# A change to a kernel

A Trainium2 kernel in raw Bass. Each change is traced through the code before it is run; then its result is given, and at the end why.

## The inputs

From the reference program:

~~~python
D_MODEL = 1024
BATCH = 1
SEQ = 256
DEPTH = 4
CTX_LEN = 256
GRID_W = 64
N_MIXERS = 3
EPS = 1e-6
NA_HEADS = 16
NA_HEAD_DIM = D_MODEL // NA_HEADS
NA_KH = 8
NA_KW = 16
NA_SCALE = NA_HEAD_DIM ** -0.5
RET_HEADS = 4
RET_QK_DIM = D_MODEL // RET_HEADS
RET_V_DIM = 2 * D_MODEL // RET_HEADS
RET_CHUNK = 128
ROPE_BASE = 10000.0
CONV_WIDTH = 31
FFN_HIDDEN = 2816
FFN_CONV_WIDTH = 3
N_NA_LAYERS = (DEPTH + 2) // 3
N_RET_LAYERS = (DEPTH + 1) // 3
N_CONV_LAYERS = DEPTH // 3
kernel_name = 'hybrid_na_retnet_conformer_dit'
F32 = jnp.float32
_drawn_inputs = setup_inputs
def setup_inputs(seed: int = 0) -> dict:
    key = jax.random.key(seed)
    ks = iter(jax.random.split(key, 48))
    D = D_MODEL
    def nrm(shape, scale):
        return jax.random.normal(next(ks), shape, F32) * scale
    base_logit = jnp.log(jnp.power(2.0, 5.0 + jnp.arange(RET_HEADS, dtype=F32)) - 1.0)
    return {
        'x': nrm((BATCH, SEQ, D), 1.0),
        'c': nrm((BATCH, D), 1.0),
        'ctx': nrm((BATCH, CTX_LEN, D), 1.0),
        'c_ctx': nrm((D,), 1.0),
        'ada_w': nrm((DEPTH, D, 6 * D), D ** -0.5),
        'ada_b': nrm((DEPTH, 6 * D), 0.02),
        'norm_mix': 1.0 + nrm((DEPTH, D), 0.1),
        'norm_ffn': 1.0 + nrm((DEPTH, D), 0.1),
        'na_w_qkv': nrm((N_NA_LAYERS, D, 3 * D), D ** -0.5),
        'na_w_o': nrm((N_NA_LAYERS, D, D), D ** -0.5),
        'na_q_gain': 1.0 + nrm((N_NA_LAYERS, NA_HEAD_DIM), 0.1),
        'na_k_gain': 1.0 + nrm((N_NA_LAYERS, NA_HEAD_DIM), 0.1),
        'na_rpb': nrm((N_NA_LAYERS, NA_HEADS, 2 * NA_KH - 1, 2 * NA_KW - 1), 0.1),
        'ret_w_q': nrm((N_RET_LAYERS, D, RET_HEADS * RET_QK_DIM), D ** -0.5),
        'ret_w_k': nrm((N_RET_LAYERS, D, RET_HEADS * RET_QK_DIM), D ** -0.5),
        'ret_w_v': nrm((N_RET_LAYERS, D, RET_HEADS * RET_V_DIM), D ** -0.5),
        'ret_w_g': nrm((N_RET_LAYERS, D, RET_HEADS * RET_V_DIM), D ** -0.5),
        'ret_w_o': nrm((N_RET_LAYERS, RET_HEADS * RET_V_DIM, D), (RET_HEADS * RET_V_DIM) ** -0.5),
        'ret_gn_gain': 1.0 + nrm((N_RET_LAYERS, RET_HEADS * RET_V_DIM), 0.1),
        'ret_decay_logit': base_logit + nrm((N_RET_LAYERS, 2, RET_HEADS), 0.1),
        'cv_w_pw1': nrm((N_CONV_LAYERS, D, 2 * D), D ** -0.5),
        'cv_b_pw1': nrm((N_CONV_LAYERS, 2 * D), 0.02),
        'cv_w_dw': nrm((N_CONV_LAYERS, CONV_WIDTH, D), CONV_WIDTH ** -0.5),
        'cv_b_dw': nrm((N_CONV_LAYERS, D), 0.02),
        'cv_ln_g': 1.0 + nrm((N_CONV_LAYERS, D), 0.1),
        'cv_ln_b': nrm((N_CONV_LAYERS, D), 0.02),
        'cv_w_pw2': nrm((N_CONV_LAYERS, D, D), D ** -0.5),
        'cv_b_pw2': nrm((N_CONV_LAYERS, D), 0.02),
        'ffn_w_up': nrm((DEPTH, D, 2 * FFN_HIDDEN), D ** -0.5),
        'ffn_w_dw': nrm((DEPTH, FFN_CONV_WIDTH, FFN_HIDDEN), FFN_CONV_WIDTH ** -0.5),
        'ffn_b_dw': nrm((DEPTH, FFN_HIDDEN), 0.02),
        'ffn_w_down': nrm((DEPTH, FFN_HIDDEN, D), FFN_HIDDEN ** -0.5),
    }
def setup_inputs(seed=0):
    import zlib
    import numpy as np
    out = dict(_drawn_inputs(seed))
    spreads = {}
    factors = {'na_q_gain': 4.091,
     'na_k_gain': 4.361,
     'na_rpb': 8.0,
     'cv_b_pw1': 8.0,
     'cv_b_dw': 8.0,
     'cv_ln_b': 8.0,
     'cv_b_pw2': 6.909,
     'ffn_b_dw': 3.375}
    for name, (base, spread) in spreads.items():
        noise = np.random.default_rng([zlib.crc32(name.encode()), seed]).standard_normal(out[name].shape)
        drawn = base * np.exp(spread * noise) if base else spread * noise
        out[name] = __import__('jax').numpy.asarray(drawn.astype(out[name].dtype))
    for name, factor in factors.items():
        out[name] = (out[name] * factor).astype(out[name].dtype)
    return out
~~~

## The kernel

This version passes the check below. Parts that the changes do not touch are left out, as marked.

~~~python
from contextlib import ExitStack
import numpy as np
import concourse.bass as bass
from concourse import mybir
F32 = mybir.dt.float32
F32R = mybir.dt.float32r
ALU = mybir.AluOpType
ACT = mybir.ActivationFunctionType
AX = mybir.AxisListType.X
P = 128
D = 1024
C = D // P
CTX = 256
SEQ = 256
T = CTX + SEQ
TB = T // P
# ... lines 17 to 20 left out
CT = slice(0, CTX)
XT = slice(CTX, T)
# ... lines 23 to 41 left out
FC = FFN_H // P
DOWN = (8, 8, 6)
SLOTS = 4
# ... lines 45 to 49 left out
FIRST_BANKS = (5, 6, 6, 4)
ADA_QK = 4
ADA_FIRST = ADA_START + ADA_QK
# ... lines 53 to 63 stand in the diff
FAR = 1e30
class Step:
    def __init__(self, first, per=0, i=0):
        self.first, self.per, self.i = first, per, i
        self.slot = first % SLOTS
        self.n = first + per * i
        self.lap = first // SLOTS + (per // SLOTS) * i
    def ahead(self, k):
        return Step(self.first + k, self.per, self.i)
def plan():
    group, tile, ready, cond = 0, 0, 0, 0
    layers = []
    for layer in range(DEPTH):
        p = {"mix": group, "mix_tile": tile, "mix_ready": ready}
        ready += 2 * C
        if layer % 3 == 0:
# ... lines 80 to 83 left out
            group, tile = p["o"] + 8, tile + 32
        elif layer % 3 == 1:
# ... lines 86 to 88 left out
            group, tile = p["o"] + 16, tile + 56
        else:
# ... lines 91 to 93 left out
            group, tile = p["o"] + 8, tile + 24
# ... lines 95 to 106 left out
        group, tile = p["down"] + C * len(DOWN), tile + 2 * FC + C
# ... lines 108 to 110 left out
class Heads:
    def __init__(self, layer):
        self.last = layer == DEPTH - 1
        self.blocks = (2, 3) if self.last else (0, 1, 2, 3)
        self.units = [(i, par, b) for i in range(C) for b in self.blocks for par in range(2)]
        self.n = len(self.units)
# ... lines 117 to 129 stand in the diff
        return sum(b < 2 for _, _, b in self.units[:n + 1])
def bodies(engine, count, unroll=False):
    if unroll:
        yield from range(count)
    else:
        with engine.Fori(0, count) as i:
            yield i
# ... lines 137 to 141 left out
def build(nc, x, ada, weights, ada_in, ada_bias, gain, na_gain, rpb, na_mask, rope, decay, dist, gn_gain,
# ... lines 143 to 145 left out
    with ctx:
        def sb(name, shape, dt=F32):
            return ctx.enter_context(nc.sbuf_tensor(name, shape, dt))
        def sem(name):
            return ctx.enter_context(nc.semaphore(name))
        X = sb("X", [P, C, T])
        Hhi = sb("Hhi", [P, C, T], F32R)
        Hlo = sb("Hlo", [P, C, T], F32R)
        Whi = sb("Whi", [P, SLOTS, GROUP], F32R)
        with nc.sbuf_tensor("raw", [P, SLOTS, GROUP], F32) as raw:
            pass
        Wlo = sb("Wlo", [P, SLOTS, GROUP], F32R)
        with nc.sbuf_tensor("scores_lo", [P, 6, T], F32R) as scores_lo:
            pass
        hb = sb("hb", [P, 2, T])
# ... lines 161 to 192 left out
        def region(*tensors):
            with ExitStack() as stack:
                return [stack.enter_context(nc.sbuf_tensor(n, s, dt)) for n, s, dt in tensors]
# ... lines 196 to 198 left out
        ada_raw, = region(("ada_raw", [P, 16, GROUP], F32))
        Ghi, Glo = region(("Ghi", [P, FC, T], F32R), ("Glo", [P, FC, T], F32R))
        _, first_squares = region(("first_skip", [P, 16 * GROUP], F32), ("first_squares", [P, C, T], F32))
        rows = hb[:, 0, :]
        cfull = hb[:, 1, 0:2 * C].rearrange("p (c s) -> p c s", s=2)
        _, ada_ring = region(("ada_skip", [P, MIXER], F32), ("ada_ring", [P, 4, GROUP], F32))
# ... lines 205 to 210 stand in the diff
        rel = rel_flat[:, CTX:].rearrange("p (h a k) -> p h a k", h=NA_HEADS, a=6)
        _, narrow_pT = region(
            ("narrow_skip", [P, 2 * C * T + TB * D + CTX + NA_HEADS * 6 * GRID_W + 2 * TB * CTX], F32),
            ("narrow_pT", [P, 2, 2, CTX], F32))
        _, rel_in = region(("na_qk", [P, 2 * C * T], F32), ("rel_in", [P, NA_HEADS // 2 * 6, GRID_W], F32))
        _, na_sq, na_root = region(("na_skip", [P, 2 * C * T + TB * D + CTX + NA_HEADS * 6 * GRID_W], F32),
# ... lines 217 to 230 left out
        U, Uhi, Ulo, odd, Wc, glu_s, Dhi, Dlo, w_hi, w_lo, one_d, pooled, products = region(
            ("U", [P, 2, 2, CTX + 2 * CONV_PAD], F32), ("Uhi", [P, 2, 2, CTX + 2 * CONV_PAD], F32R),
            ("Ulo", [P, 2, 2, CTX + 2 * CONV_PAD], F32R), ("odd", [P, 2, T], F32), ("Wc", [P, C, T], F32),
            ("glu_s", [P, 2, T], F32), ("Dhi", [P, 2, PE_TAPS, P], F32R), ("Dlo", [P, 2, PE_TAPS, P], F32R),
            ("w_hi", [P, C, PE_TAPS], F32R), ("w_lo", [P, C, PE_TAPS], F32R), ("one_d", [P, P], F32),
            ("pooled", [P, 2, T], F32), ("products", [P, PRODUCTS, T], F32))
        bank = [ctx.enter_context(nc.psum_tensor(f"bank{b}", [P, 512], F32)) for b in range(8)]
        first_ada = [sem(f"first_ada{s}") for s in range(16)]
# ... lines 239 to 244 stand in the diff
        cond_weighed = sem("cond_weighed")
        cond_scaled = sem("cond_scaled")
        cond_summed = sem("cond_summed")
# ... lines 248 to 253 left out
        lo_split = sem("lo_split")
        weights_used = sem("weights_used")
        tile_free = sem("tile_free")
# ... lines 257 to 280 left out
        h_ready = sem("h_ready")
# ... lines 282 to 350 left out
        FREE0 = 4
# ... lines 352 to 396 left out
        def _(sp):
# ... lines 398 to 418 left out
            for layer, p in enumerate(layers):
# ... lines 420 to 423 left out
                done = SLOTS * (ADA_QK - 1) if layer == 0 else 0
# ... lines 425 to 432 left out
        def _(pool):
# ... lines 434 to 456 left out
            def pairs_staged(layer):
# ... lines 458 to 462 left out
                for half in range(2):
                    if half:
                        pool.wait_ge(rel_ready, 2 * j + 1)
                    for par in range(2):
                        for a in range(6):
                            at = (j * NA_HEADS + some * half) * RPB_H * RPB_W + (a + 5 - par) * RPB_W - 48
                            src = bass.AP(rpb.tensor, at, [[1, GRID_W], [RPB_H * RPB_W, some], [1, GRID_W]])
                            dst = rel_in[:, :, :].rearrange("p (h a) k -> p h a k", a=6)
# ... lines 471 to 502 left out
                    out_tile = p["mix_tile"] + 24
# ... lines 504 to 520 left out
                    out_tile = p["mix_tile"] + 48
# ... lines 522 to 542 left out
                    out_tile = p["mix_tile"] + 16
# ... lines 544 to 551 left out
        def _(pe):
            t = nc.tensor
            def idle_products(count, b=7):
                for n in range(count):
                    t.transpose(bank[b][:, 0:P], ident[:, :], ident[:, :])
# ... lines 557 to 560 left out
            def three_moving(dst, st, w, hi, lo, start, stop):
                t.matmul(dst, hi, Whi[:, st.slot, w], start=start, stop=False)
                t.matmul(dst, lo, Whi[:, st.slot, w], start=False, stop=False)
                return t.matmul(dst, hi, Wlo[:, st.slot, w], start=False, stop=stop)
            def tile(index, static, groups, hi, lo, tok, ready=None):
                pe.wait_ge(tile_free, index + 1)
                dst, k, count = bank[static % 4], 0, sum(n for _, n in groups)
                for st, n in groups:
                    pe.wait_ge(lo_split, st.n + 1)
                    for q in range(n):
                        if ready:
                            pe.wait_ge(ready[0], ready[1] + k + 1)
                        last = three(dst[:, tok], st, slice(P * q, P * q + P), hi[:, k, tok], lo[:, k, tok],
                                     k == 0, k == count - 1)
                        k += 1
                    last.then_inc(weights_used, 1)
# ... lines 577 to 614 left out
            def last_halves(index, tiles, groups, hi, lo, r):
                for m in tiles:
                    pe.wait_ge(tile_free, index + m + 1)
                    k, count = 0, sum(n for _, n in groups[m])
                    for st, n in groups[m]:
                        pe.wait_ge(lo_split, st.n + 1)
                        for q in range(n):
                            last = three(bank[m][:, CT], st, slice(P * q, P * q + P), hi[:, k, CT], lo[:, k, CT],
                                         k == 0, k == count - 1)
                            k += 1
                    last.then_inc(ctx_made, 1)
                done = 0
                for m in tiles:
                    k = 0
                    for st, n in groups[m]:
                        for q in range(n):
                            if done == 5:
                                norm_sum(r, CT)
                            if done == 10:
                                norm_spread(r, CT)
                            last = three(bank[9 - m][:, XT], st, slice(P * q, P * q + P), hi[:, k, XT],
                                         lo[:, k, XT], k == 0, k == count - 1)
                            k, done = k + 1, done + 1
                        last.then_inc(weights_used, 1)
# ... lines 639 to 652 left out
            def norm_sum(r, tok):
                pe.wait_ge(sum_step, sum_first(r + 1) - (2 if tok == CT and HALVED[r] == 2 else 0))
# ... lines 655 to 663 left out
            def first_norm_sum():
                for n, (done, c) in enumerate(((first_added, 3), (first_added_too, 7))):
                    pe.wait_ge(done, 3)
# ... lines 667 to 680 left out
            def first_tile(step, m, chunks):
                pe.wait_ge(lo_split, step.n + 1)
                for k in chunks:
                    pe.wait_ge(h_ready, 2 * k + 2)
                    last = three(bank[m][:, :], step, slice(P * k, P * k + P), Hhi[:, k, :], Hlo[:, k, :],
                                 k == 0, k == C - 1)
                    if k == C - 1:
                        last.then_inc(weights_used, 1)
            def first_tiles(p, steps):
                pe.wait_ge(tile_free, p["mix_tile"] + 4)
# ... lines 691 to 709 left out
            def tokens_major(first, count, tile0):
                for i, peeled_off in peeled(pe, count // 2):
                    for y in range(2):
                        for b in range(TB):
                            if not peeled_off:
                                pe.wait_ge(tile_free, tile0 + b + 1 + TB * (y - 1) + 2 * TB * i)
                            elif V_BANKS[y][b] < 4:
                                pe.wait_ge(tile_free, tile0 + V_BANKS[y][b] + 1)
                        for quarter in range(4):
                            st = Step(first + 4 * y + quarter, 8, i)
                            pe.wait_ge(lo_split, st.n + 1)
                            for q in range(2):
                                k = 2 * quarter + q
                                for b in range(TB):
                                    tk = slice(P * b, P * b + P)
# ... lines 725 to 730 stand in the diff
                qk0 = 2 * C * j
                def head_sum(k_static, k, tok):
                    pe.wait_ge(qk_squared, qk0 + k + 1)
                    t.matmul(bank[4 + k_static % 2][:, tok], one_head[:, :], na_sq[:, k_static % 2, tok],
                             start=True, stop=True).then_inc(qk_summed, 1)
                for nth, tok in ((0, ALL), (1, XT if last_layer else ALL)):
                    for i, first in ((0, True), (1, False)) if layer == 0 else peeled(pe, 2):
# ... lines 738 to 749 left out
                            three_tiles(p["mix_tile"], steps[:3], p["mix_ready"], 2 * layer)
# ... lines 751 to 753 left out
                                tile(p["mix_tile"] + k, m, [(steps[m], C)], Hhi, Hlo, tok)
# ... lines 755 to 757 left out
                                ada_slice(n)
                            if layer == 0 and n < ADA_QK and m == 3:
                                ada_cols(ADA_START + n)
# ... lines 761 to 768 stand in the diff
                    half = slice(64 * par, 64 * par + 64)
                    if n >= 4:
                        pe.wait_ge(exped, h.u0 + n - 3)
# ... lines 772 to 778 left out
                def turn(n):
                    i, par, b = h.units[n]
# ... lines 781 to 789 left out
                    last.then_inc(p_turned, 1)
                def attend(n):
# ... lines 792 to 829 stand in the diff
                        three_tiles(p["mix_tile"], [Step(p["mix"] + m) for m in range(3)], p["mix_ready"], 2)
                    for m in range(3 if first else 0, 4):
                        tile(p["mix_tile"] + m + 4 * i, m, [(Step(p["mix"] + m, 4, i), C)], Hhi, Hlo, ALL)
                tokens_major(p["v"], 4, p["mix_tile"] + 16)
                pe.wait_ge(rope_step, 17)
                def scores(h):
                    for kb in range(TB):
                        if h and kb < 3:
                            pe.wait_ge(weighted, 3 * (h - 1) + kb + 1)
                        elif h == 0 and kb in (0, 2):
                            pe.wait_ge(tile_free, FREE0 + p["mix_tile"] + (28 if kb == 0 else 29))
                        dst = bank[kb][:, :] if kb < 2 else bank[2][:, CTX * (kb - 2):CTX * (kb - 1)]
# ... lines 842 to 846 left out
                def mix_values(h):
                    for kb in range(TB):
                        pe.wait_ge(score_lo, 3 * h + min(kb, 2) + 1)
                        for b in range(0 if kb < 2 else 2, TB):
                            if h and kb == 0:
                                pe.wait_ge(gn_done, TB * (h - 1) + b + 1)
                            if h == 0 and kb == 0 and b == 0:
                                pe.wait_ge(tile_free, FREE0 + p["mix_tile"] + 32)
# ... lines 855 to 870 left out
                            tile(p["mix_tile"] + 32 + m, m, [(Step(p["g"] + m), C)], Hhi, Hlo, ALL)
                    mix_values(h)
                tile(p["mix_tile"] + 34, 2, [(Step(p["g"] + 2), C)], Hhi, Hlo, ALL)
# ... lines 874 to 882 left out
                        tile(p["mix_tile"] + 32 + m + 4 * i, m, [(Step(p["g"] + m, 4, i), C)], Hhi, Hlo, ALL)
                groups = [[(Step(p["o"] + 2 * m), 8), (Step(p["o"] + 2 * m + 1), 8)] for m in range(C)]
                for m in range(C - 1):
                    tile(p["mix_tile"] + 48 + m, m, groups[m], Yhi, Ylo, ALL,
                         (tile_free, FREE0 + p["mix_tile"] + 32) if m == 0 else None)
                last_halves(p["mix_tile"] + 52, (3,), groups[4:], Yhi, Ylo, 3)
            def conv(p):
# ... lines 890 to 892 left out
                        three_tiles(p["mix_tile"], steps + [steps[1].ahead(1)], p["mix_ready"], 4)
                    else:
                        for m in range(1 if c == 1 else 0, 2):
                            tile(p["mix_tile"] + 2 * c + m, 2 * c + m, [(steps[m], C)], Hhi, Hlo, ALL)
                def taps_of(c):
# ... lines 898 to 902 left out
                    for n, tap in enumerate(pe_taps):
                        window = slice(tap, tap + CTX)
                        hi, lo = Uhi[:, k, :, window], Ulo[:, k, :, window]
                        dst = bank[6 + k][:, :].rearrange("p (s n) -> p s n", s=2)
# ... lines 907 to 947 left out
                groups = [[(Step(p["o"] + m), C)] for m in range(C)]
                for i, first in ((0, True), (1, False)):
                    if first:
                        two_tiles(p["mix_tile"] + 16, [Step(p["o"] + m) for m in range(2)], ALL, p["o_ready"])
                    for m in range(2 if first else 0, 4 if first else 2):
                        tile(p["mix_tile"] + 16 + m + 4 * i, m, groups[m if first else 4 + m], Hhi, Hlo, ALL)
                last_halves(p["mix_tile"] + 20, (2, 3), groups[4:], Hhi, Hlo, 5)
            def ffn(layer, p):
# ... lines 956 to 972 left out
                groups = [[(Step(p["down"] + 3 * m + q), DOWN[q]) for q in range(3)] for m in range(C)]
# ... lines 974 to 1004 left out
        def _(act):
            a = nc.scalar
            def split_group(st):
                act.wait_ge(raw_loaded[st.slot], 16 * (st.lap + 1))
                a.activation(Whi[:, st.slot, :], raw[:, st.slot, :], ACT.Copy).then_inc(hi_split, 1)
            def split(st):
                st = st.ahead(LEAD)
                if not isinstance(st.n, int) or st.n < n_groups:
                    split_group(st)
            def load_weights(n, per=0, i=0):
                act.dma_start(cond_w[:, n % COND_SLOTS, :], ada[4 * ADA_FIRST + n + per * i, :, :])\
                    .then_inc(cond_loaded[n % COND_SLOTS], 16)
            def sum_products(n, per=0, i=0):
                nth = shared_before(n)
                act.wait_ge(cond_scaled, nth + 1 + per * i)
                w = cond_w[:, n % COND_SLOTS, :]
                a.activation(w, w, ACT.Copy, accum_out=cond_sum[:, n % COND_SLOTS, 0:1]).then_inc(cond_summed, 1)
            def reload(n, end, per=0, i=0):
                if n + COND_SLOTS < end:
                    if shared(n):
                        act.wait_ge(cond_summed, shared_before(n) + 1 + per * i)
                    else:
                        act.wait_ge(cond_weighed, weighed(n) + per * i)
                    load_weights(n + COND_SLOTS, per, i)
            def square_last(r, tok):
                if tok == CT:
                    act.wait_ge(ctx_added, ctx_first(r + 1))
                else:
                    act.wait_ge(tile_free, FREE0 + residual_end(r))
# ... lines 1034 to 1039 left out
            def high(r, half, first, end):
                k0 = 2 * C * r + (C * half if r < 2 * DEPTH - 1 else 0)
                hs = XT if half else CT
# ... lines 1043 to 1065 left out
            def na(layer, p):
                j = layer // 3
                last_layer = layer == DEPTH - 1
                qk0 = 2 * C * j
                def root_of(k_static, k, tok):
# ... lines 1071 to 1081 stand in the diff
                    for i in bodies(act, 2, layer == 0):
                        for m in range(4):
                            k = 8 * nth + m + 4 * i
                            st = Step(p["mix"] + 8 * nth + m, 4, i)
                            act.wait_ge(weights_used, st.n + 1)
# ... lines 1087 to 1091 left out
                        root_of(3, 8 * nth + 3 + 4 * i, tok)
                if layer == 0:
                    act.wait_ge(ada_used, ADA_QK)
# ... lines 1095 to 1115 stand in the diff
                    act.wait_ge(p_turned, h.u0 + n + 1)
                    before = n // 4 - (4 if last_layer else 2)
                    if before >= 0:
                        act.wait_ge(attended, h.u0 // 4 + before + 1)
                    a.activation(wide_pT[:, h.parity(i), par, :, P * (b - 2):P * (b - 1)],
                                 bank[4 + n % 2][:, :].rearrange("p (k q) -> p k q", q=P), ACT.Copy)\
                        .then_inc(wide_copied, 1)
                def exponentials(n):
                    i, par, b = h.units[n]
                    keys = CT if b < 2 else ALL
                    act.wait_ge(peaked, h.u0 + n + 1)
                    if n >= 6:
                        act.wait_ge(p_turned, h.u0 + n - 5)
                    a.activation(prob[n % 6][:, keys], bank[n % 4][:, keys], ACT.Exp, bias=peak[:, n % 4:n % 4 + 1],
                                 scale=1.0 if b < 2 else -1.0, accum_out=psum_p[:, n // 2 % 4, par:par + 1]).then_inc(exped, 1)
# ... lines 1131 to 1139 stand in the diff
                        if 0 <= n - 6 < h.n and h.units[n - 6][2] >= 2:
# ... lines 1141 to 1151 stand in the diff
                    if layer == 0 and m:
                        for n in in_out(m - 1):
                            reload(n, p["cond_end"])
            def retention(p):
                act.wait_ge(weights_used, p["mix"])
# ... lines 1157 to 1165 left out
                for i in bodies(act, 2):
                    for y in range(2):
                        for quarter in range(4):
                            split(Step(p["v"] + 4 * y + quarter, 8, i))
                        act.wait_ge(weights_used, Step(p["v"] + 4 * y + 3, 8, i).n + 1)
# ... lines 1171 to 1179 left out
                def high_scores(h):
                    act.wait_ge(ret_scored, 3 * h + 3)
                    for b in range(3):
                        act.wait_ge(weighted, 3 * h + b + 1)
                        a.activation(Ahi[h][b], A[h % 2][b], ACT.Copy).then_inc(score_hi, 1)
# ... lines 1185 to 1197 left out
                for c in range(RET_VC):
                    act.wait_ge(gn_turned, c + 1)
                    a.activation(OT[:, c, :], bank[4 + c % 4][:, :], ACT.Copy).then_inc(ot_copied, 1)
                a.preload_act_table(ACT.Silu)
                for i, first in peeled(act, 4):
                    for m in range(4):
                        st = Step(p["g"] + m, 4, i)
                        act.wait_ge(weights_used, st.n + 1)
# ... lines 1206 to 1209 left out
                        a.activation(Yhi[:, m + 4 * i, :], ring[m], ACT.Copy).then_inc(y_hi, 1)
# ... lines 1211 to 1235 left out
                    act.wait_ge(tile_free, FREE0 + p["mix_tile"] + 2 * c + 1)
# ... lines 1237 to 1349 left out
        def _(dve):
# ... lines 1351 to 1355 left out
            def split(st):
                st = st.ahead(LEAD)
                if not isinstance(st.n, int) or st.n < n_groups:
                    split_group(st)
            mod_slices = mod[:, :, :, :].rearrange("p l c s -> p (l c) s")
            bias_slices = bias_ada[:, :, :].rearrange("p l c -> p (l c)")
            def weigh(n, scratch, per=0, i=0, follows=True):
                slot = n % COND_SLOTS
                dve.wait_ge(cond_loaded[slot], 16 * (n // COND_SLOTS + 1) + 16 * (per // COND_SLOTS) * i)
                if follows:
                    cond_store(n - COND_SLOTS, per, i)
                    dve.wait_ge(mod_ready, 4 * ADA_FIRST + n - COND_SLOTS + 1 + per * i)
                w = cond_w[:, slot, :]
                first = weighed(n - 1) if n else 0
                for q, r in enumerate((1,) if shared(n) else (0, 1)):
                    if first + q:
                        dve.wait_ge(cond_weighed, first + q + per * i)
                    last = v.scalar_tensor_tensor(scratch, w, 1.0, cond[:, r, :],
                                                  ALU.mult, ALU.mult, accum_out=cond_sum[:, slot, r:r + 1])
                    last.then_inc(cond_weighed, 1)
# ... lines 1376 to 1417 left out
            def normed_chunks(r, half, first, end):
                layer, part = r // 2, r % 2
                hs = XT if half else CT
# ... lines 1421 to 1446 left out
            def first_scale(half, done):
                at = slice(4 * half, 4 * half + 4)
                dve.wait_ge(mod_ready, 8 * (half + 1))
                v.scalar_tensor_tensor(scale[:, 0, at, :], mod[:, 0, C + 4 * half:C + 4 * half + 4, :], 1.0,
                                       gains[:, 0, 0, at].unsqueeze(2).to_broadcast([P, 4, 2]),
                                       ALU.add, ALU.mult).then_inc(done, 1)
                dve.wait_ge(done, 1)
            def first_chunks(first, end, splits):
                def low(n):
                    c, half = divmod(n, 2)
                    hs = XT if half else CT
                    dve.wait_ge(h_hi, n + 1)
                    v.scalar_tensor_tensor(Hlo[:, c, hs], ring[n % 4][:, hs], mod[:, 0, c, half:half + 1],
                                           Hhi[:, c, hs].bitcast(F32), ALU.add, ALU.subtract).then_inc(h_ready, 1)
                for c in range(first, end):
                    for half, hs in halves(ALL):
                        n = 2 * c + half
                        if n >= 4:
                            dve.wait_ge(h_ready, n - 3)
                        v.scalar_tensor_tensor(ring[n % 4][:, hs], X[:, c, hs], scale[:, 0, c, half:half + 1],
                                               spread_bank(0, ALL)[:, hs], ALU.mult, ALU.mult).then_inc(norm_scaled, 1)
# ... lines 1468 to 1472 left out
            def norm_halves(r, tiles, add_half, following):
# ... lines 1474 to 1480 left out
                if len(tiles) == 2:
                    dve.wait_ge(weights_used, following[0].n + 1)
# ... lines 1483 to 1486 left out
                dve.wait_ge(weights_used, following[1].n + 1)
# ... lines 1488 to 1493 left out
            def add_half(layer, part):
                def add(m, src, half, hs, done):
                    v.scalar_tensor_tensor(X[:, m, hs], src[:, hs], mod[:, layer % 2, C * (3 * part + 2) + m, half:half + 1],
                                           X[:, m, hs], ALU.mult, ALU.add).then_inc(done, 1)
                return add
            def residual(layer, part, src, m, tok):
# ... lines 1500 to 1502 left out
                last.then_inc(tile_free, 1)
            def projected(layer, part, first, stride, tok, hosted, end=0):
# ... lines 1505 to 1507 left out
                for m in range(whole):
# ... lines 1509 to 1513 left out
                    dve.wait_ge(weights_used, st.ahead(stride - 1).n + 1)
                    residual(layer, part, bank[m % 4], m, tok)
                    split(st.ahead(stride - 1))
                    for n in hosted(stride * m + stride - 1):
                        weigh(n, hb[:, :, :].rearrange("p k t -> p (k t)"))
                if end:
                    cond_flush(end)
                if whole < C:
                    for q in range(stride * (C - whole) - 2):
# ... lines 1523 to 1545 stand in the diff
                qk0 = 2 * C * j
                for nth, tok in ((0, ALL), (1, XT if last_layer else ALL)):
                    part = 1 - nth
                    def normed(m, k, i, tok):
# ... lines 1550 to 1552 left out
                        v.scalar_tensor_tensor(QK[:, C * part + m + 4 * i, tok], bank[m][:, tok],
                                               qk_gain[:, j, part:part + 1],
                                               na_root[:, m, tok], ALU.mult, ALU.mult).then_inc(tile_free, 1)
                    for i in bodies(dve, 2, layer == 0):
                        n = 2 * nth + i if layer == 0 else ADA_QK
                        for m in range(4):
# ... lines 1559 to 1563 left out
                            if m:
                                normed(m - 1, k - 1, i, tok)
                            if layer or k:
# ... lines 1567 to 1575 stand in the diff
                    keys = CT if b < 2 else ALL
                    dve.wait_ge(scored, h.u0 + n + 1)
                    if b >= 2:
                        at = CTX + (2 * i + par) * 6 * GRID_W + (2 * GRID_W if b == 2 else 0)
                        bias = bass.AP(rel_flat[:, :].tensor, rel_flat[:, :].offset,
# ... lines 1581 to 1592 left out
                def scale_wide(s):
                    if h.units[2 * s][2] >= 2:
                        dve.wait_ge(inverted, h.u0 // 2 + s + 1)
                        for par in range(2):
                            p = prob[(2 * s + par) % 6]
                            v.tensor_scalar(p, p, rinv[:, s % 4, par:par + 1], None, ALU.mult).then_inc(wide_scaled, 1)
                def copy_turned(n):
                    i, par, b = h.units[n]
# ... lines 1601 to 1603 left out
                    v.tensor_copy(narrow_pT[:, par, :, P * b:P * b + P],
                                  bank[4 + n % 2][:, CT].rearrange("p (k q) -> p k q", q=P)).then_inc(narrow_copied, 1)
                def out_low(n):
# ... lines 1607 to 1613 stand in the diff
                    if 2 * s < h.n:
                        peaks(2 * s)
# ... lines 1616 to 1620 left out
                        if 0 <= n < h.n and h.units[n][2] < 2:
                            copy_turned(n)
                    if 0 < s <= h.n // 2:
# ... lines 1624 to 1633 stand in the diff
            def retention(p):
                cos, sin = cos_sin[:, 0, :], cos_sin[:, 1, :]
                dve.wait_ge(cos_loaded, 32)
# ... lines 1637 to 1644 left out
                for i in bodies(dve, 4):
                    for k in range(2):
                        split(Step(p["mix"] + 2 * k, 4, i))
                        st = Step(p["mix"] + 2 * k + 1, 4, i)
                        dve.wait_ge(weights_used, st.n + 1)
# ... lines 1650 to 1654 left out
                        v.tensor_copy(QKr[:, j, CT], first[:, CT]).then_inc(tile_free, 1)
                        v.tensor_tensor(rope_t[:, 2, :], second[:, XT], sin, ALU.mult)
                        v.tensor_tensor(rope_t[:, 3, :], second[:, XT], cos, ALU.mult)
                        v.tensor_copy(QKr[:, j + 1, CT], second[:, CT]).then_inc(tile_free, 1)
                        dve.wait_ge(tile_free, FREE0 + p["mix_tile"] + 2 * k + 2 + 4 * i)
# ... lines 1660 to 1664 left out
                for i in bodies(dve, 2):
                    for y in range(2):
                        for quarter in range(4):
                            split(Step(p["v"] + 4 * y + quarter, 8, i))
                        for b in range(TB):
                            dve.wait_ge(ret_v_hi, TB * y + b + 1 + 2 * TB * i)
                            at = bass.ts(2 * i + y, 512)
                            v.tensor_tensor(Vlo[:, b, at], bank[V_BANKS[y][b]][:, :], Vhi[:, b, at].bitcast(F32),
                                            ALU.subtract).then_inc(tile_free, 1)
# ... lines 1674 to 1715 left out
            def conv(p):
# ... lines 1717 to 1732 left out
                for c in range(C):
# ... lines 1734 to 1741 left out
                    dve.wait_ge(tile_free, FREE0 + p["mix_tile"] + 2 * c + 1)
                    dve.sem_inc(tile_free, 1)
                    done = (len(taps) + 1) * c
# ... lines 1745 to 1793 left out
                    dve.wait_ge(tile_free, FREE0 + p["mix_tile"] + 16 + c - 1)
# ... lines 1795 to 1805 left out
                        dve.wait_ge(tile_free, FREE0 + p["mix_tile"] + 16 + c - 1)
# ... lines 1807 to 1891 left out
    for layer in range(DEPTH):
# ... lines 1893 to 1967 left out
~~~

## The check

Each version is built for the chip and then run in the instruction-level simulator with its race detector on. The run must end, and the outputs must be finite and agree with the reference within bounds. A version can fail by a data race, a semaphore race, a deadlock, NaN or inf, wrong values, a read of memory that it has not written, or a refusal by the build. The simulator fills memory that was never written with NaN and refuses most reads of bytes that still belong to an earlier tile.

## Change 1, to the kernel above

~~~diff
--- before.py
+++ after.py
@@ -53,11 +53,10 @@
 QUAD = P // 4
 COND_SLOTS = 3
 PER_LAP = 3
-IN_V = 8
-V_LATE = 2
-LATE_SPLITS = (5, 9)
+IN_V = 4
+OUT_SPLITS = ((17, 19, 21), (13, 14, 15))
 IN_HEADS = 0
-IN_O = ()
+IN_O = (0, 1, 3, 4)
 IN_DOWN = ((0, 0, 1, 1) + tuple(range(2, 21)), tuple(g for g in range(20) if g % 4 != 3))
 HALVED = (0, 2, 1, 1, 1, 2, 1, 0)
 V_BANKS = (6, 7, 0, 1), (2, 3, 4, 5)
@@ -117,13 +116,19 @@
         self.u0 = 8 * C if self.last else 0
         self.wide0 = 4 * C if self.last else 0
         per = 2 * len(self.blocks)
+        self.fill = (3, 3, 2) * TB if self.last else (3, 3, 2) + (2,) * 12
+        self.filled = [sum(self.fill[:s]) for s in range(len(self.fill) + 1)]
+        self.splits = OUT_SPLITS[self.last]
         self.ends = {n: (n // per, 0 if n % 8 == 3 and not self.last else 1) for n in range(3, self.n, 4)}
     def group(self, n):
         return n // 4
     def parity(self, i):
         return i % 2 if self.last else 0
-    def out_bank(self, i, stream):
-        return 6 + (i % 2 if self.last else stream)
+    def items(self, s):
+        return range(self.filled[s], self.filled[s + 1]) if s < len(self.fill) else range(0)
+    def block_after(self, s):
+        done = self.filled[s] if 0 < s < len(self.filled) else 0
+        return done // C - 1 if done and done % C == 0 else None
     def wide(self, n):
         return self.wide0 + sum(b >= 2 for _, _, b in self.units[:n + 1])
     def narrow(self, n):
@@ -205,6 +210,8 @@
         _, cond_w = region(("cond_skip", [P, 2 * FC * T], F32), ("cond_w", [P, COND_SLOTS, GROUP], F32))
         _, cond = region(("cond_in_skip", [P, RETENTION], F32), ("cond", [P, 2, D], F32))
         _, cos_sin = region(("cos_skip", [P, 2 * C * T + 2 * TB * D], F32), ("cos_sin", [P, 2, SEQ], F32))
+        Out, = region(("Out", [P, 2 * C, T], F32R))
+        Ohi, Olo = Out[:, 0:C, :], Out[:, C:2 * C, :]
         QK, V, rel_flat, wide_pT = region(
             ("QK", [P, 2 * C, T], F32), ("V", [P, TB, D], F32), ("rel", [P, CTX + NA_HEADS * 6 * GRID_W], F32),
             ("wide_pT", [P, 2, 2, TB, CTX], F32))
@@ -239,6 +246,7 @@
         ada_loaded = [sem(f"ada_loaded{s}") for s in range(4)]
         ada_used = sem("ada_used")
         v_made = sem("v_made")
+        v_block = sem("v_block")
         cond_spread = sem("cond_spread")
         cond_ready = sem("cond_ready")
         cond_loaded = [sem(f"cond_loaded{s}") for s in range(COND_SLOTS)]
@@ -725,6 +733,20 @@
                                     last = three_moving(bank[V_BANKS[y][b]][:, :], st, slice(512 * q, 512 * q + 512),
                                                         Hhi[:, k, tk], Hlo[:, k, tk], k == 0, k == C - 1)
                             last.then_inc(weights_used, 1)
+            def values_early(first, tile0):
+                for b in range(TB):
+                    if V_BANKS[0][b] < 4:
+                        pe.wait_ge(tile_free, tile0 + V_BANKS[0][b] + 1)
+                for quarter in range(4):
+                    st = Step(first + quarter)
+                    pe.wait_ge(lo_split, st.n + 1)
+                    for q in range(2):
+                        k = 2 * quarter + q
+                        for b in range(TB):
+                            tk = slice(P * b, P * b + P)
+                            last = three_moving(bank[V_BANKS[0][b]][:, :], st, slice(512 * q, 512 * q + 512),
+                                                Hhi[:, k, tk], Hlo[:, k, tk], k == 0, k == C - 1)
+                    last.then_inc(weights_used, 1)
             def na(layer, p):
                 j = layer // 3
                 last_layer = layer == DEPTH - 1
@@ -761,8 +783,23 @@
                         head_sum(3, 8 * nth + 3 + 4 * i, tok)
                 if layer == 0:
                     pe.wait_ge(mod_ready, 4 * ADA_FIRST)
-                tokens_major(p["v"], 2, p["mix_tile"] + 16)
+                values_early(p["v"], p["mix_tile"] + 16)
                 h = Heads(layer)
+                v0 = (TB + 2) * j
+                def late_values(n):
+                    b, k = divmod(n, C)
+                    st = Step(p["v"] + 4 + k // 2)
+                    if b == 0:
+                        pe.wait_ge(lo_split, st.n + 1)
+                    elif k == 0:
+                        pe.wait_ge(v_made, v0 + 2 + b)
+                    tk = slice(P * b, P * b + P)
+                    last = three_moving(bank[7][:, :], st, slice(512 * (k % 2), 512 * (k % 2) + 512),
+                                        Hhi[:, k, tk], Hlo[:, k, tk], k == 0, k == C - 1)
+                    if b == TB - 1 and k % 2:
+                        last.then_inc(weights_used, 1)
+                    elif k == C - 1:
+                        last.then_inc(v_block, 1)
                 def scores(n):
                     i, par, b = h.units[n]
                     keys = CT if b < 2 else ALL
@@ -792,38 +829,41 @@
                     i, stream = h.ends[n]
                     copies(n - 1)
                     copies(n)
-                    if h.group(n) >= 2:
-                        pe.wait_ge(h_ready, p["o_ready"] + h.group(n) - 1)
+                    if h.group(n) >= 1:
+                        pe.wait_ge(h_ready, p["o_ready"] + h.group(n))
+                    if i >= C // 2:
+                        pe.wait_ge(v_made, v0 + 2 + TB)
                     turned = wide_pT[:, h.parity(i), :, :, :] if stream else narrow_pT
                     n_keys = TB if stream else 2
                     for kb in range(n_keys):
                         for par in range(2):
-                            last = t.matmul(bank[h.out_bank(i, stream)][64 * par:64 * par + 64, 0:CTX],
+                            last = t.matmul(bank[6][64 * par:64 * par + 64, 0:CTX],
                                             V[:, kb, NA_HD * (2 * i + par):NA_HD * (2 * i + par + 1)],
                                             turned[:, par, kb, :], start=kb == 0, stop=kb == n_keys - 1)
                     last.then_inc(attended, 1)
                 for s in range(h.n // 2 + 4):
                     if s == 0:
                         pe.wait_ge(tile_free, FREE0 + p["mix_tile"] + 2 * C + TB)
-                    if s == 1:
-                        pe.wait_ge(tile_free, FREE0 + p["mix_tile"] + 2 * C + 2 * TB)
                     for n in (2 * s, 2 * s + 1):
                         if n < h.n:
                             scores(n)
-                    if s < 4:
-                        idle_products(16 if s == 3 else 5)
+                    items = h.items(s)
+                    for n in items[:1]:
+                        late_values(n)
                     for n in (2 * s - 6, 2 * s - 5):
                         if 0 <= n < h.n:
                             turn(n)
+                    for n in items[1:]:
+                        late_values(n)
                     if 2 * s - 7 in h.ends:
                         attend(2 * s - 7)
                 tok = XT if last_layer else ALL
                 pe.wait_ge(h_ready, p["o_ready"] + (C if last_layer else 2 * C))
                 groups = [[(Step(p["o"] + m), C)] for m in range(C)]
                 for m in range(C if last_layer else C - 2):
-                    tile(p["mix_tile"] + 24 + m, m, groups[m], Hhi, Hlo, tok)
+                    tile(p["mix_tile"] + 24 + m, m, groups[m], Ohi, Olo, tok)
                 if not last_layer:
-                    last_halves(p["mix_tile"] + 28, (2, 3), groups[4:], Hhi, Hlo, 1)
+                    last_halves(p["mix_tile"] + 28, (2, 3), groups[4:], Ohi, Olo, 1)
             def retention(p):
                 for i, first in peeled(pe, 4):
                     if first:
@@ -1071,11 +1111,16 @@
                     act.wait_ge(qk_summed, qk0 + k + 1)
                     a.activation(na_root[:, k_static % 4, tok], bank[4 + k_static % 2][:, tok], ACT.Sqrt,
                                  bias=eps[:, :], scale=1.0 / NA_HD).then_inc(qk_root, 1)
-                def evict_v(y):
-                    act.wait_ge(weights_used, p["v"] + 4 * y + 4)
+                def evict_early():
+                    act.wait_ge(weights_used, p["v"] + 4)
                     for b in range(2, TB):
-                        a.activation(V[:, b, 512 * y:512 * (y + 1)], bank[V_BANKS[y][b]][:, :], ACT.Copy)\
-                            .then_inc(v_made, 1)
+                        a.activation(V[:, b, 0:512], bank[V_BANKS[0][b]][:, :], ACT.Copy).then_inc(v_made, 1)
+                def evict_late(b):
+                    if b == TB - 1:
+                        act.wait_ge(weights_used, p["v"] + 8)
+                    else:
+                        act.wait_ge(v_block, (TB - 1) * j + b + 1)
+                    a.activation(V[:, b, 512:1024], bank[7][:, :], ACT.Copy).then_inc(v_made, 1)
                 if layer:
                     a.preload_act_table(ACT.Sqrt)
                 for nth, tok in ((0, ALL), (1, XT if last_layer else ALL)):
@@ -1095,21 +1140,16 @@
                     for n in range(COND_SLOTS):
                         load_weights(n)
                 a.preload_act_table(ACT.Exp)
-                late = V_LATE if layer == 0 else 0
-                for q in range(8 - late):
+                for q in range(4):
                     split(Step(p["v"] + q))
-                    if layer == 0 and q == 5:
-                        evict_v(0)
                     if layer == 0 and q:
                         sum_products(q - 1)
                         reload(q - 1, p["cond_end"])
-                    if layer and q in (5, 7):
-                        evict_v(q // 2 - 2)
-                if late:
-                    sum_products(7 - late)
-                    reload(7 - late, p["cond_end"])
+                evict_early()
+                split(Step(p["v"] + 4))
                 if layer == 0:
-                    evict_v(1)
+                    sum_products(3)
+                    reload(3, p["cond_end"])
                 h = Heads(layer)
                 def copy_turned(n):
                     i, par, b = h.units[n]
@@ -1131,9 +1171,11 @@
                 def out_high(n):
                     i, stream = h.ends[n]
                     act.wait_ge(attended, h.u0 // 4 + n // 4 + 1)
-                    a.activation(Hhi[:, i, XT if stream else CT], bank[h.out_bank(i, stream)][:, 0:CTX], ACT.Copy)\
+                    a.activation(Ohi[:, i, XT if stream else CT], bank[6][:, 0:CTX], ACT.Copy)\
                         .then_inc(h_hi, 1)
                 for s in range(h.n // 2 + 5):
+                    if h.block_after(s) is not None:
+                        evict_late(h.block_after(s))
                     for n in (2 * s, 2 * s + 1):
                         if n < h.n:
                             exponentials(n)
@@ -1141,11 +1183,8 @@
                             copy_turned(n - 6)
                     if 2 * s - 9 in h.ends:
                         out_high(2 * s - 9)
-                    if s < late:
-                        sum_products(8 - late + s)
-                        reload(8 - late + s, p["cond_end"])
-                    if s in LATE_SPLITS[:late]:
-                        split(Step(p["v"] + 8 - late + LATE_SPLITS.index(s)))
+                    if s in h.splits:
+                        split(Step(p["v"] + 5 + h.splits.index(s)))
                 a.preload_act_table(ACT.Sqrt)
                 for m in range(C if last_layer else C - 2):
                     split(Step(p["o"] + m))
@@ -1523,23 +1562,17 @@
                         split(Step(first + stride * whole + q))
                     norm_halves(r, tuple(range(whole, C)), add_half(layer, part),
                                 [Step(first + stride * C - 2 + n) for n in range(2)])
-            def tokens_major(first, count, dst, hosts=False, late=0, shared_from=None):
-                for i in bodies(dve, count // 2):
-                    for y in range(2):
-                        for quarter in range(4 - late * y):
-                            split(Step(first + 4 * y + quarter, 8, i))
-                            if hosts:
-                                weigh(4 * y + quarter, hb[:, :, :].rearrange("p k t -> p (k t)"),
-                                      follows=4 * y + quarter >= COND_SLOTS)
-                        if y and late:
-                            weigh(8 - late, hb[:, :, :].rearrange("p k t -> p (k t)"))
-                        dve.wait_ge(weights_used, Step(first + 4 * y + 3, 8, i).n + 1)
-                        for b in range(TB if shared_from is None else 2):
-                            v.tensor_copy(dst[:, b, bass.ts(2 * i + y, 512)], bank[V_BANKS[y][b]][:, :])\
-                                .then_inc(tile_free, 1)
-                        if shared_from is not None:
-                            dve.wait_ge(v_made, shared_from + 2 * y + 2)
-                            dve.sem_inc(tile_free, 2)
+            def values_early(first, hosts, made):
+                for quarter in range(4):
+                    split(Step(first + quarter))
+                    if hosts:
+                        weigh(quarter, hb[:, :, :].rearrange("p k t -> p (k t)"), follows=quarter >= COND_SLOTS)
+                dve.wait_ge(weights_used, first + 4)
+                for b in range(2):
+                    v.tensor_copy(V[:, b, 0:512], bank[V_BANKS[0][b]][:, :]).then_inc(tile_free, 1)
+                dve.wait_ge(v_made, made + 2)
+                dve.sem_inc(tile_free, 2)
+                split(Step(first + 4))
             def na(layer, p):
                 j = layer // 3
                 last_layer = layer == DEPTH - 1
@@ -1567,9 +1600,9 @@
                                 split(Step(p["mix"] + 8 * nth + m, 4, i))
                         normed(3, 8 * nth + 3 + 4 * i, i, tok)
                 dve.wait_ge(rel_ready, 2 * j + 2)
-                late = V_LATE if layer == 0 else 0
                 v.memset(rel_flat[:, 0:CTX], 0.0).then_inc(biased, 1)
-                tokens_major(p["v"], 2, V, layer == 0, late, 4 * j)
+                v0 = (TB + 2) * j
+                values_early(p["v"], layer == 0, v0)
                 h = Heads(layer)
                 def peaks(n):
                     i, par, b = h.units[n]
@@ -1607,7 +1640,7 @@
                     i, stream = h.ends[n]
                     hs = XT if stream else CT
                     dve.wait_ge(h_hi, p["o_ready"] + n // 4 + 1)
-                    v.tensor_tensor(Hlo[:, i, hs], bank[h.out_bank(i, stream)][:, 0:CTX], Hhi[:, i, hs].bitcast(F32),
+                    v.tensor_tensor(Olo[:, i, hs], bank[6][:, 0:CTX], Ohi[:, i, hs].bitcast(F32),
                                     ALU.subtract).then_inc(h_ready, 1)
                 dve.wait_ge(biased, j + 1)
                 for s in range(h.n // 2 + 5):
@@ -1624,10 +1657,10 @@
                         scale_wide(s - 1)
                     if 2 * s - 9 in h.ends:
                         out_low(2 * s - 9)
-                    if s < late - 1:
-                        weigh(9 - late + s, narrow_pT[:, :, :, :].rearrange("p a b c -> p (a b c)"))
-                    if s - 1 in LATE_SPLITS[:late]:
-                        split(Step(p["v"] + 8 - late + LATE_SPLITS.index(s - 1)))
+                    if s - 1 in h.splits:
+                        split(Step(p["v"] + 5 + h.splits.index(s - 1)))
+                dve.wait_ge(v_made, v0 + 2 + TB)
+                dve.sem_inc(tile_free, TB)
                 tok = XT if last_layer else ALL
                 projected(layer, 0, p["o"], 1, tok, in_out if layer == 0 else lambda m: (),
                           0 if layer else IN_V + IN_HEADS + len(IN_O))
~~~

### Trace

1. Hunks in order.
- Constants: `IN_V` 8→4, `IN_O` (0,1,3,4), `OUT_SPLITS` replaces `V_LATE`/`LATE_SPLITS`.
- `Heads`: adds `fill`, `filled`, `splits`, `items`, `block_after`; drops `out_bank`.
- New region `Out` [P,16,T] F32R at the region base, where `QK` [P,16,T] F32 also starts; `Ohi` = chunks 0-7, `Olo` = chunks 8-15.
- New semaphore `v_block`.
- PE `values_early`: V columns 0:512 into banks 6,7,0,1.
- PE `late_values`: V columns 512:1024 into bank 7, one token block at a time.
- PE `attend` and head loop: always bank 6, new waits, `idle_products` and the `s == 1` wait removed, output projection reads `Ohi`/`Olo`.
- ACT: `evict_early`, `evict_late`, moved splits, `out_high` writes `Ohi`.
- DVE: `values_early`, `out_low` writes `Olo`, trailing `sem_inc(tile_free, TB)`.

2. `fill` by hand. Layer 0: (3,3,2)+(2,)*12 sums to 32 over 15 steps; `filled` = 0,3,6,8,10,…,32. `block_after` gives 0 at s=3, 1 at s=7, 2 at s=11, 3 at s=15. Layer 3: (3,3,2)*4 = 32 over 12 steps; blocks at s=3,6,9,12. The PE loops run 36 and 20 steps, so all 32 items and 4 evictions are issued.

3. Semaphore totals. `v_made`: 2 early + 4 late = 6 per layer, matching `v0 = (TB + 2) * j`. `v_block`: incremented at k=7 for b=0,1,2; at b=3, k=7 the first branch takes `weights_used`; 3 per layer matches `(TB - 1) * j + b + 1`. `weights_used`: 4 early, 4 late at b=3, k=1,3,5,7, reaching `p["v"] + 8`, which `evict_late(3)` awaits. `tile_free`: 2 copies + `sem_inc` 2 + `sem_inc` TB = 8, the old total.

4. Bank 7. First late write at s=0 follows `pe.wait_ge(tile_free, FREE0 + mix_tile + 2*C + TB)`. That value 20 needs the DVE copies of banks 6 and 7 (`V_BANKS[0][0:2]`) and the `sem_inc` of 2 behind `v_made >= made + 2`. Block b≥1 starts after `v_made >= v0 + 2 + b`, the eviction of block b−1. `attend` no longer uses bank 7. Closed.

5. The removed `s == 1` wait guarded banks 2-5 against the y=1 V tiles, which no longer exist. What used those banks before: the last QK tiles (banks 2,3, read by `normed`, counts ≤16) and `head_sum` banks 4,5, read by `root_of`, whose `na_root` feeds `normed`. The s=0 wait for 20 comes after the `normed` counts. No access is left uncovered.

6. Weight slots. `late_values` at b=0 waits `lo_split >= v+4+k//2+1`. `split` works `LEAD` groups ahead; `LEAD` is left out. With SLOTS=4, groups v+4..v+7 must be resident together: the splits `Step(v+0..v+4)` are issued before the loop, and `Step(v+5..v+7)` come at s=17,19,21 (layer 0) or 13,14,15 (layer 3), after the b=3 releases at PE s=11..14 or s=9..11. This fits a lead of 3: `split(Step(v+4))` yields v+7, whose slot held v+3, released in `values_early`. The loader's waits are left out.

7. `Out` over `QK`. `part = 1 - nth`, and nth=1 is trimmed to XT in the last layer, so chunks 0-7 hold Q and 8-15 hold K. `Ohi[:, i, hs]` lands on Q chunk i, `Olo[:, i, hs]` on K chunk i. Could a score still read those bytes? Layer 0 units for i: n=8i..8i+7, b = 0,0,1,1,2,2,3,3. The narrow end is n=8i+3, stream CT. `attend(8i+3)` issues at s=4i+5. The scores of n=8i+6 and 8i+7, keys ALL, reading K chunk i including CT, issue at s=4i+3, earlier on PE. The Trainium skill, page "PSUM — Partial Sum Buffer", states that matmuls start and complete in program order, so `attended` implies those scores are finished. `out_high` waits on `attended`; `out_low` waits on `h_hi`. DVE has also passed `dve.wait_ge(scored, h.u0 + n + 1)` in `peaks` up to n=2s+1 ≥ 8i+12 by s=4i+6, and ACT passed `peaked` waits for the same units, which gives a direct semaphore chain. For i=7: out at s=34, all 64 scores awaited. Scores issued later belong to chunk i+1 or beyond, other bytes. Layer 3: end n=4i+3 is the last unit of i, so all its scores precede it.

8. Who writes `Out` before it is read. Layer 0: both streams for all 8 chunks, 16 `h_ready` increments, awaited by `o_ready + 2*C`. Layer 3: only XT is written and `tok = XT` is read, after `o_ready + C`. `out_low` reads `Ohi` after `h_hi`. Aliased regions read as F32R matmul operands already exist (`Ghi`, `Uhi`), each written by an engine with an F32R output, as here. `Out` is 16×512×4 = 32 KiB, the size of `QK`, so no growth. The next user of these bytes, `Ghi`, follows the norm, which follows the residual behind the projection tiles.

9. Single bank 6. `attend` of group g≥1 waits `h_ready >= o_ready + g`, the `out_low` of group g−1, itself behind `out_high`. Group 0 follows the s=0 wait. Deadlock check: PE attends group g (n=4g+3) at s=2g+5; ACT does `out_high` of g−1 at s=2g+4, after exponentials 4g+8, 4g+9, whose scores PE issued at its s=2g+4. DVE `out_low` at s=2g+4 likewise needs only PE steps ≤2g+4. ACT's step 2g+4 needs `attended` for g−1 (PE s=2g+3). No cycle.

10. Eviction cycle check. ACT `evict_late(0)` opens s=3 and needs PE items of s=2; PE needs it at s=3 after `scores(6,7)`, which wait `exped >= n−3` = 4, exponentials of ACT s≤1. Later, s=7: PE scores 14,15 need exponentials ≤11 (ACT s=5); ACT reaching s=7 needs turns ≤ n=7 issued by… `exponentials(13)` at ACT s=6 waits `p_turned >= 8`, turn 7, PE s=6. Satisfied before PE blocks at s=7. `attend` for i≥4 waits `v_made >= v0+6`: layer 0 at PE s=21 against eviction at ACT s=15; layer 3 at n=19, PE s=13, against ACT s=12, which needs PE s=11. Heads i<4 read V columns below 512, covered by step 4.

11. Late splits and H. ACT split at s=13 in layer 3 waits on a raw load behind `weights_used` from PE s≤11, already reachable. `Hhi`/`Hlo` stay intact through the loop since outputs moved to `Out`; their next writer is the norm after the projection.

12. Conditioning work. Weighs 0-3 stay in V, `follows` only at quarter 3; four more move to `IN_O`, total 4+0+4 = 8 as before. Their scratch is `hb`, as in `projected`. ACT's output loop prints `reload(n, …)` for `in_out(m - 1)`; `reload` picks `cond_summed` or `cond_weighed` by `shared(n)`. `shared` and `in_out` are left out. `reload(3)` loads weight 6 into slot 0 after `sum_products(3)`; weigh 4 needs weight 4, loaded at `reload(1)`. Consistent on the printed lines.

13. Weighing. No printed line yields a race, cycle or miscount. The riskiest new access is `out_low` writing `Olo[:, i, CT]` over K chunk i, closed by `dve.wait_ge(h_hi, …)` behind `act.wait_ge(attended, …)` and the earlier `scored` waits. Residual risk lies in unseen lines: the loader, `shared`/`in_out`, and `v_made` taking increments only from ACT in order. The forecast is a pass.

Verdict before the run: it passes the check (chance of passing: 66 in 100).

### Result

The version passed the check. It also gave the right result on a Trainium2 chip.

## Why change 1 passed

A near version failed with a data race:

~~~text
RaceCondition: Single-core race (core 0)
WRITE(raw) without proper synchronization with prior op READ(Wlo) which is PE instruction #822, but this WRITE is only synchronized with PE instructions through #817. The current op is SDMA packets on HWDGE queue of SP (qSPDynamicHW) engines 0,1,2,3,4,5,6,7,8,9,10,11,12,13,14,15 (#59 on engine 0).
Prior Instruction I-2474 :  PE Matmult out=[dt.float32@bank7_set:[[512, 128], [1, 512]]] in=[dt.float32r@Wlo_set:[[4096, 128], [1, 512]], dt.float32r@Hhi_set+384:[[4096, 128], [1, 128]]] start_tensor_calc=False stop_tensor_calc=False tile_size=(128, 128) tile_position=(0, 0) 
[cut]
~~~

From that version to this one:

~~~diff
--- before.py
+++ after.py
@@ -797,8 +797,8 @@
                     last = three_moving(bank[7][:, :], st, slice(512 * (k % 2), 512 * (k % 2) + 512),
                                         Hhi[:, k, tk], Hlo[:, k, tk], k == 0, k == C - 1)
-                    if k == C - 1:
+                    if b == TB - 1 and k % 2:
+                        last.then_inc(weights_used, 1)
+                    elif k == C - 1:
                         last.then_inc(v_block, 1)
-                    if b == TB - 1 and k % 2:
-                        t.nop().then_inc(weights_used, 1)
                 def scores(n):
                     i, par, b = h.units[n]
@@ -1117,5 +1117,8 @@
                         a.activation(V[:, b, 0:512], bank[V_BANKS[0][b]][:, :], ACT.Copy).then_inc(v_made, 1)
                 def evict_late(b):
-                    act.wait_ge(v_block, TB * j + b + 1)
+                    if b == TB - 1:
+                        act.wait_ge(weights_used, p["v"] + 8)
+                    else:
+                        act.wait_ge(v_block, (TB - 1) * j + b + 1)
                     a.activation(V[:, b, 512:1024], bank[7][:, :], ACT.Copy).then_inc(v_made, 1)
                 if layer:
~~~

The easiest place to break is the release of weight slots v+4..v+7 inside `late_values`. Each slot is read again in every token block, at two values of k, so it is free only after the b=3 matmuls at k=1,3,5,7. `raw` is allocated and closed just before `Wlo`, and the message shows the two share bytes: the loader's DMA into `raw` overwrites what PE reads as `Wlo`.

The line that keeps it right is `last.then_inc(weights_used, 1)` under `if b == TB - 1 and k % 2`. `last` is the third matmul of `three_moving`, the one reading `Wlo[:, st.slot, w]`. The rule is in the Trainium skill, page "PSUM — Partial Sum Buffer": an increment on a matmul fires at completion, while one on a trailing nop can fire with the matmul in flight.

The near version used `t.nop().then_inc(weights_used, 1)`. Its message agrees with that rule: the SP DMA's WRITE(raw) was synchronized only through PE #817, while #822, I-2474, reads `Wlo` and `Hhi_set+384` (chunk 0, token 384, so b=3 and k=0) into bank7. That is the third matmul of k=0, which reads the slot of group v+4 that the nop after k=1 released. The SP wait is left out; it is likely on `weights_used`.

At b=3, k=7 the matmul now carries `weights_used` and not `v_block`, so `evict_late(3)` waits for `p["v"] + 8`, and `v_block` counts 3 per layer.

The trace in hindsight. Steps 3 and 6 decided it: step 3 placed the `weights_used` increments at b=3, k=1,3,5,7 and matched `p["v"] + 8` and `(TB - 1) * j + b + 1`. Neither step said that the release is sound because the increment sits on the matmul that reads `Wlo`. Step 13 ranked the `Olo` write riskiest, whereas the near fault lay in the slot release.

Step 6 guessed `LEAD` as 3 and lacked the loader's waits; step 11 assumed that wait; step 7 inferred the Q and K chunk order; step 12 lacked `shared` and `in_out`. The pass and the chip run show that these gaps hid no fault that the check finds; they do not confirm the guessed values.

To carry over. When a change moves the point at which PE releases a weight slot, check that the increment sits on the last matmul that reads the slot, or on a later matmul, and not on a following nop with no covering wait or drain between. If that matmul used to carry another semaphore's increment, recount that semaphore and check what its waiter now waits on.
